# A change to a kernel

A Trainium2 kernel in raw Bass. Each change is traced through the code before it is run; then its result is given, and at the end why.

## The inputs

From the reference program:

~~~python
D_MODEL = 1024
BATCH = 1
SEQ = 256
DEPTH = 2
N_MIXERS = 2
N_EVEN = (DEPTH + 1) // 2
N_ODD = DEPTH // 2
N_MOD = 6
POOL_WINDOWS = (2, 4, 8, 16)
N_POOL_GROUPS = len(POOL_WINDOWS)
POOL_GROUP_DIM = D_MODEL // N_POOL_GROUPS
N_HEADS = 8
HEAD_DIM = D_MODEL // (2 * N_HEADS)
V_HEAD_DIM = 2 * HEAD_DIM
LAMBDA_VEC_INIT_STD = 0.1
N_BUCKETS = 32
MAX_DISTANCE = 128
Q_BLOCK = 128
D_FF = ((8 * D_MODEL // 3 + 255) // 256) * 256
N_EXPERTS = 8
TOP_K = 2
D_FF_EXPERT = 7 * D_MODEL // 2
EPS = 1e-6
kernel_name = "hybrid_pool_diffattn_moe_trunk"
_drawn_inputs = setup_inputs
def setup_inputs(seed: int = 0) -> dict:
    key = jax.random.key(seed)
    ks = jax.random.split(key, 17)
    f32 = jnp.float32
    D = D_MODEL
    nrm = lambda k, shape, fan_in: jax.random.normal(k, shape, f32) * (fan_in ** -0.5)
    return {
        "x": jax.random.normal(ks[0], (BATCH, SEQ, D), f32),
        "c": jax.random.normal(ks[1], (BATCH, D), f32),
        "w_mod": nrm(ks[2], (DEPTH, D, N_MOD * D), D) * 0.5,
        "b_mod": 0.01 * jax.random.normal(ks[3], (DEPTH, N_MOD * D), f32),
        "norm_g": 1.0 + 0.05 * jax.random.normal(ks[4], (DEPTH, 4, D), f32),
        "pool_w": nrm(ks[5], (N_EVEN, N_POOL_GROUPS, POOL_GROUP_DIM, POOL_GROUP_DIM), POOL_GROUP_DIM),
        "pool_scale": 1.0 + 0.1 * jax.random.normal(ks[6], (N_EVEN, D), f32),
        "w_qkv": nrm(ks[7], (N_ODD, D, 3 * D), D),
        "w_o": nrm(ks[8], (N_ODD, D, D), D),
        "subln_g": 1.0 + 0.05 * jax.random.normal(ks[9], (N_ODD, V_HEAD_DIM), f32),
        "lambda_vecs": LAMBDA_VEC_INIT_STD * jax.random.normal(ks[10], (N_ODD, 4, HEAD_DIM), f32),
        "rel_bias": 0.5 * jax.random.normal(ks[11], (N_BUCKETS, N_HEADS), f32),
        "ffn_w_gu": nrm(ks[12], (N_EVEN, D, 2 * D_FF), D),
        "ffn_w_down": nrm(ks[13], (N_EVEN, D_FF, D), D_FF),
        "w_router": nrm(ks[14], (N_ODD, D, N_EXPERTS), D),
        "moe_w_gu": nrm(ks[15], (N_ODD, N_EXPERTS, D, 2 * D_FF_EXPERT), D),
        "moe_w_down": nrm(ks[16], (N_ODD, N_EXPERTS, D_FF_EXPERT, D), D_FF_EXPERT),
    }
def setup_inputs(seed=0):
    import zlib
    import numpy as np
    out = dict(_drawn_inputs(seed))
    spreads = {}
    factors = {}
    for name, (base, spread) in spreads.items():
        noise = np.random.default_rng([zlib.crc32(name.encode()), seed]).standard_normal(out[name].shape)
        drawn = base * np.exp(spread * noise) if base else spread * noise
        out[name] = __import__('jax').numpy.asarray(drawn.astype(out[name].dtype))
    for name, factor in factors.items():
        out[name] = (out[name] * factor).astype(out[name].dtype)
    return out
~~~

## The kernel

This version passes the check below. Parts that the changes do not touch are left out, as marked.

~~~python
import math
from contextlib import ExitStack
import numpy as np
import concourse.bass as bass
from concourse import mybir
from concourse.alu_op_type import AluOpType as ALU
ACT = mybir.ActivationFunctionType
AX_X = mybir.AxisListType.X
F32 = mybir.dt.float32
F32R = mybir.dt.float32r
BF16 = mybir.dt.bfloat16
I32 = mybir.dt.int32
U32 = mybir.dt.uint32
P = 128
D = 1024
S = 256
T = S // P
# ... lines 18 to 30 left out
RAW = 6
SPL = 3
UNIT = 2048
# ... lines 34 to 40 left out
HEAD = [(1, 0), (1, 1), (1, 2), (1, 3), (0, 0), (0, 1), (2, 0), (0, 2), (2, 1), (0, 3), (2, 2), (2, 3),
# ... lines 42 to 58 left out
MIX_ORDER = (1, 0)
# ... lines 60 to 81 left out
ROW = [[0, 1, 2, 3, 4, 5], [6, 0, 1, 2, 3, 4]]
# ... lines 83 to 127 left out
def build_trunk(nc, x, c, w_mod, b_mod, norm_g, pool_w, pool_scale, w_qkv, w_o, subln_g, lambda_vecs,
# ... lines 129 to 135 left out
    with ExitStack() as ctx:
        def sb(name, shape, dt=F32):
            return ctx.enter_context(nc.sbuf_tensor(name, shape, dt))
        def sem(name):
            return ctx.enter_context(nc.semaphore(name))
# ... lines 141 to 143 left out
        raw = sb("raw", [P, RAW, UNIT])
# ... lines 145 to 148 left out
        xs = sb("xs", [P, T, D])
        hs = sb("hs", [P, T, D])
# ... lines 151 to 185 left out
        ident, ones, before, slots = (consts[:, i, :] for i in range(4))
# ... lines 187 to 228 left out
        halves = rows[:, :, :].rearrange("p r d -> p (r d)")
        ring = [raw[:, (R_MOE + i) % RAW, :] for i in range(RAW)] + [halves[:, 5 * D:7 * D]]
        for i in range(SPL):
            ring += [ring_w[:, h * SPL + (Q_WO + i) % SPL, :] for h in range(2)]
        ring += [halves[:, 0:2 * D], halves[:, 2 * D:4 * D], scr[:, 0:2 * D]]
# ... lines 234 to 246 left out
        wide_src = tmp[0:1, 0:2 * D]
# ... lines 248 to 250 left out
        moe_out = scr[:, 2048:4096].rearrange("p (t d) -> p t d", t=T)
# ... lines 252 to 255 left out
        hg = hs[:, 0, 0:256 * GROUPS]
# ... lines 257 to 261 left out
        ps = ctx.enter_context(nc.psum_tensor("ps", [P, 8, 512], F32))
        def bank(b, n=512):
# ... lines 264 to 268 left out
        def head_slot(r):
# ... lines 270 to 272 left out
            return raw[:, r % RAW, :], raw_loaded[r % RAW], raw_loads(r)
# ... lines 274 to 277 left out
        def scattered_ps(t, half):
            b0, b1 = SCATTER_BANK[t][2 * half:2 * half + 2]
            return ps[:, b0:b1 + 1, 0:256]
        def by_quarter(x):
            return x.rearrange("p (q d) -> p q d", q=2)
# ... lines 283 to 298 left out
        x_loaded = sem("x_loaded")
        c_loaded = sem("c_loaded")
        consts_loaded = sem("consts_loaded")
        more_consts_loaded = sem("more_consts_loaded")
        pool_loaded = [sem(f"pool_loaded{i}") for i in range(2)]
        small_loaded = sem("small_loaded")
        lam_loaded = sem("lam_loaded")
# ... lines 306 to 315 stand in the diff
        first_hi = sem("first_hi")
        first_lo = sem("first_lo")
        mcol_loaded = sem("mcol_loaded")
        cols_ps = sem("cols_ps")
        cols_ready = sem("cols_ready")
        col_ps = sem("col_ps")
        col_step = sem("col_step")
# ... lines 323 to 333 left out
        gated = sem("gated")
        scaled = sem("scaled")
        scale_folded = sem("scale_folded")
        ss_ready = sem("ss_ready")
        half_ready = sem("half_ready")
        half_ps = sem("half_ps")
        y_half = sem("y_half")
# ... lines 341 to 411 left out
        g_hi = sem("g_hi")
        g_lo = sem("g_lo")
        g_turned = sem("g_turned")
        e_sg = sem("e_sg")
        e_act = sem("e_act")
        e_turned = sem("e_turned")
        y_ps = sem("y_ps")
# ... lines 419 to 424 stand in the diff
        sum_done = sem("sum_done")
        stored = sem("stored")
        ring_loaded = [raw_loaded[(R_MOE + i) % RAW] for i in range(RAW)] + slot_loaded
        def loads_at(m):
            i = m % RING
            return 16 * (m // RING + 1) + (raw_loads(R_MOE + i) - 32 if i < RAW else 32 * (i < RAW + WIDE))
        block = ctx.enter_context(nc.Block())
        @block.sync
        def _(sp):
            def load(r, rounds, halves):
                if 3 <= r < RAW + WIDE:
                    _, landed, n = head_slot(r - 3)
                    sp.wait_ge(landed, n)
                if RAW + WIDE <= r < R_FFN + RAW:
                    u = r - RAW - WIDE if r < 2 * RAW + WIDE else r - RAW
                    if HEAD[u][0] == 2:
                        sp.wait_ge(gate_done, u + 1 - summed(u))
                    else:
                        sp.wait_ge(head_done, summed(u))
                if r >= R_FFN + RAW:
                    sp.wait_ge(unit_done, finished(r - RAW))
                dst, landed, _ = head_slot(r)
                for view, src in halves(dst):
                    sp.dma_start(view, src).then_inc(landed, 16)
            def mod_unit(l, g, pair):
                def halves(dst):
                    for kk in range(2):
                        yield (dst[:, kk * D:(kk + 1) * D],
                               w_mod[l].rearrange("(p k) f -> p k f", k=KC)[:, pair * 2 + kk, g * D:(g + 1) * D])
                return halves
            def gu_unit(w, width, chunk, kh):
                def halves(dst):
                    v = dst.rearrange("p (k g j) -> p k g j", k=4, g=2)
                    src = w.rearrange("(k p) f -> p k f", p=P)
                    for g in range(2):
                        yield v[:, :, g, :], src[:, kh * 4:kh * 4 + 4, bass.ds(chunk * FC + g * width, FC)]
                return halves
            def down_unit(w, chunk):
                def halves(dst):
                    for j in range(2):
                        yield dst[:, j * D:(j + 1) * D], w[bass.ds((chunk * 2 + j) * P, P), :]
                return halves
            def col_unit(w, col, kh):
                def halves(dst):
                    v = dst.rearrange("p (k j) -> p k j", k=4)
                    src = w.rearrange("(k p) f -> p k f", p=P)
                    for i in range(2):
                        yield v[:, 2 * i:2 * i + 2, :], src[:, kh * 4 + 2 * i:kh * 4 + 2 * i + 2, col:col + 512]
                return halves
            sp.dma_start(silu_c[:, :], c.rearrange("a (p k) -> (a p) k", k=KC)).then_inc(c_loaded, 16)
            for r, (g, pair) in enumerate(HEAD):
                load(r, 0, mod_unit(0, g, pair))
                if r == 1:
                    sp.dma_start(pool_band, pool_in.rearrange("p (g s) -> p g s", g=4)).then_inc(pool_loaded[0], 16)
                    sp.dma_start(xs[:, :, :], x[0].rearrange("(t p) d -> p t d", p=P)).then_inc(x_loaded, 16)
                if r == 3:
                    sp.dma_start(poolw, pool_w[0].rearrange("g (c p) e -> p g c e", p=P)).then_inc(pool_loaded[1], 16)
# ... lines 482 to 498 left out
            def experts(ps_no):
                u0 = ps_no * NE * EXPERT_UNITS
                def unit(m, e, later, last, src):
                    i = m % RING
                    if ps_no == 0 and m < RING and not last:
                        if i < RAW:
                            sp.wait_ge(unit_done, finished(R_MOE + i - RAW))
                        elif i == RAW:
                            sp.wait_ge(unit_used, Q_WO + 1)
                        elif i < RAW + 1 + 2 * SPL:
                            sp.wait_ge(unit_used, Q_WO + 2 + (i - RAW - 1) // 2)
                        elif i == RAW + 1 + 2 * SPL:
                            sp.wait_ge(gated, 2 * T + 2)
                        elif i == RAW + 2 + 2 * SPL:
                            sp.wait_ge(h_ready, 4 * T)
                        else:
                            sp.wait_ge(lg_ps, 2)
                    if ps_no or m >= RING or later:
                        sp.wait_ge(unit_used, Q_MOE + u0 + m - RING + 1 + EXPERT_UNITS * e)
                    sp.dma_start(ring[i], src).then_inc(ring_loaded[i], 16)
# ... lines 519 to 544 left out
                else:
                    with sp.Fori(0, NE - 1) as e:
                        expert(e, False)
                over = None
                if ps_no == 0:
                    sp.wait_ge(route_ready, 1)
                    over = sp.value_load(flag[0:1, 0:1], min_val=0, max_val=1)
                expert(NE - 1, True)
                return over
            over = experts(0)
            with sp.If(over > 0):
# ... lines 556 to 564 stand in the diff
        @block.gpsimd
        def _(pool):
            pool.dma_start(mcol[0:6 * KC, :], b_mod[0, :].rearrange("(r j) -> r j", j=P)).then_inc(mcol_loaded, 16)
            for i in range(3):
                pool.dma_start(mcol[(6 + i) * KC:(7 + i) * KC, :],
                               norm_g[i // 2, 2 * (i % 2), :].rearrange("(r j) -> r j", j=P)).then_inc(mcol_loaded, 16)
# ... lines 571 to 578 stand in the diff
            pool.memset(bias_row[:, S:S + P], NEG).then_inc(dist_ready, 1)
            pool.memset(minus_half[:, :], -0.5).then_inc(half_ready, 1)
            pool.memset(rows[:, 5, :], 0.0).then_inc(rows_zeroed, 1)
            pool.memset(zeros[:, :], 0.0).then_inc(zeros_ready, 1)
            pool.wait_ge(rows_zeroed, 2)
            pool.dma_start(rows[0:1, 5, :], b_mod[0:1, 5 * D:6 * D]).then_inc(bmod_loaded[1], 16)
            def next_gain(i, before):
                pool.wait_ge(row_done, done_rank(*before))
                pool.dma_start(gain[:, i % 2, :], norm_g[i // 4, i % 4, :].partition_broadcast(P)).then_inc(gain_loaded[i % 2], 16)
            def inverse_roots(i, col):
                for t in range(T):
                    cc = 4 * i + col + t
                    pool.wait_ge(ss_ready, cc + 1)
# ... lines 592 to 626 left out
            for i in range(4):
                pool.wait_ge(f_ahi, i + 3)
                part = slice(32 * i, 32 * i + 32)
                pool.dma_start(bias_rows[part].rearrange("q h k -> q (h k)"),
# ... lines 631 to 642 left out
            pool.dma_start(gain[:, 0, :], norm_g[1, 2, :].partition_broadcast(P)).then_inc(gain_loaded[0], 16)
# ... lines 644 to 649 left out
            pool.memset(moe_out, 0.0).then_inc(moe_cleared, 1)
            pool.wait_ge(moe_cleared, 3)
            for acc in acc_dram:
                pool.dma_start(acc[0:S, :].rearrange("(t p) d -> p t d", p=P), moe_out).then_inc(acc_cleared, 16)
                pool.dma_start(acc[S:S + P, :], moe_out[:, 0, :]).then_inc(acc_cleared, 16)
# ... lines 655 to 657 left out
            pool.dma_start(h_dram.rearrange("(t p) d -> p t d", p=P), hs[:, :, :]).then_inc(h_stored, 16)
            pool.wait_ge(h_stored, 16)
            pool.wait_ge(acc_cleared, 32 * ROUNDS)
            def experts(ps_no):
# ... lines 662 to 703 left out
                dst = moe_out
                if ps_no:
                    pool.wait_ge(g_turned, j0 + NE - 1)
                    dst = hs[:, :, :]
                pool.dma_start(dst, acc_dram[ps_no][0:S, :].rearrange("(t p) d -> p t d", p=P)).then_inc(acc_loaded, 16)
                return over
            over = experts(0)
# ... lines 711 to 717 stand in the diff
                act.wait_ge(raw_loaded[r % RAW], raw_loads(r) + 32 * rounds)
                if q >= SPL - 1:
                    act.wait_ge(unit_used, max(q - SPL + 1, 1) + qo)
                act.activation(whi[:, q % SPL, :], raw[:, r % RAW, :], ACT.Copy).then_inc(hi_ready, 1)
            def square_x(i, t):
                if i == 0:
                    act.wait_ge(x_loaded, 16)
                else:
                    act.wait_ge(x_done, T * (i - 1) + t + 1)
                act.activation(ysb[:, t, :], xs[:, t, :], ACT.Square, scale=D ** -0.5,
                               accum_out=ss[:, 4 * i + t:4 * i + t + 1]).then_inc(ss_ready, 1)
            def normalize_tile(i, t):
                act.wait_ge(rstd_ready, 4 * i + t + 1)
                act.activation(hs[:, t, :], xs[:, t, :], ACT.Copy, scale=rstd[:, 4 * i + t:4 * i + t + 1]).then_inc(h_ready, 1)
            def square_mixed(t):
                i = MIX_ORDER.index(t)
                act.wait_ge(mix_ps, i + 1)
                act.activation(hs[:, t, :].rearrange("p (h d) -> p h d", h=2), ps[:, 4 + 2 * t:6 + 2 * t, :],
                               ACT.Square, scale=D ** -0.5, accum_out=ss[:, 2 + i:3 + i]).then_inc(ss_ready, 1)
# ... lines 737 to 748 left out
            act.activation(bias_row[:, 0:S], ps[0:NH, 5, 0:S], ACT.Copy, scale=HD ** 0.5).then_inc(dist_ready, 1)
            def copy_wide(i, b, dst):
                act.wait_ge(wide_ps, i + 1)
                act.copy(dst.rearrange("p (h d) -> p h d", h=2), ps[:, b:b + 2, :]).then_inc(wide_ready, 1)
# ... lines 753 to 759 left out
            for b in range(4):
                act.wait_ge(pooled_ps, b + 1)
                for k in (2 * b, 2 * b + 1):
                    act.activation(pooled_t[:, k, :], ps[:, 4 + b, (k % 2) * S:(k % 2) * S + S], ACT.Copy,
                                   scale=modc[:, 0, k:k + 1]).then_inc(pooled_ready, 1)
# ... lines 765 to 776 left out
            def first_high(k):
                u, kk = divmod(k, 4)
                act.wait_ge(raw_loaded[(R_FFN + u) % RAW], raw_loads(R_FFN + u))
                part = slice(512 * kk, 512 * kk + 512)
                act.activation(whi[:, u, part], raw[:, (R_FFN + u) % RAW, part], ACT.Copy).then_inc(hi_ready if kk == 3 else first_hi, 1)
# ... lines 782 to 806 left out
            def modulate_tile(t, b):
                act.wait_ge(ht_ps, 4 + 2 * t + b + 1)
                for k0 in (4 * b, 4 * b + 2):
                    for k in (k0, k0 + 1):
                        act.activation(hv3[:, k, t * P:t * P + P], ps[:, 4 + 2 * t + b, (k % 4) * P:(k % 4) * P + P], ACT.Identity,
                                       scale=modc[:, 0, k:k + 1], bias=modc[:, 1, k:k + 1]).then_inc(ht_v, 1)
# ... lines 813 to 815 left out
            def square_down_half(t):
                act.wait_ge(half_ps, t + 1)
                act.activation(hs[:, t, 0:512], ps[:, 4 + 2 * t, :], ACT.Square, scale=D ** -0.5,
                               accum_out=ss_half[:, Y1[t] - Y1[0]:Y1[t] - Y1[0] + 1]).then_inc(y_half, 1)
            def square_down(t):
# ... lines 821 to 824 left out
                act.activation(hs[:, t, 512:D], ps[:, 5 + 2 * t, :], ACT.Square, scale=D ** -0.5,
                               accum_out=ss[:, Y1[t]:Y1[t] + 1]).then_inc(ss_ready, 1)
            def square_residual(t):
                act.wait_ge(tile_half, 3 * t + 2)
                act.activation(ysb[:, t, 0:512], xs[:, t, 0:512], ACT.Square, scale=D ** -0.5,
                               accum_out=ss_half[:, X2[t] - Y1[0]:X2[t] - Y1[0] + 1])
                act.wait_ge(x_done, T + t + 1)
                act.activation(ysb[:, t, 512:D], xs[:, t, 512:D], ACT.Square, scale=D ** -0.5,
                               accum_out=ss[:, X2[t]:X2[t] + 1]).then_inc(ss_ready, 1)
# ... lines 834 to 843 left out
            act.wait_ge(ss_ready, 4 * 2 + T)
# ... lines 845 to 847 left out
            def qkv_out(g):
                act.wait_ge(unit_used, Q_QKV + 2 * g + 2)
                b = 4 + 2 * (g % 2) if g else 0
                src = ps[:, b:b + 2, :]
                c = QKV_ORDER[g]
                if c < 4:
                    dst = qk_t[:, 4 * c:4 * c + 4, :].rearrange("p (b m) s -> p b (m s)", b=2)
                else:
                    dst = vs[:, :, (c - 4) * 512:(c - 3) * 512]
                act.copy(dst, src).then_inc(qkv_ready, 1)
# ... lines 858 to 865 left out
            def project_high(u):
# ... lines 867 to 869 left out
                act.activation(o_hi[u], raw[:, (R_WO + u) % RAW, :], ACT.Copy).then_inc(hi_ready, 1)
# ... lines 871 to 873 left out
            def exps(h):
                act.wait_ge(sc_max, h + 1)
                a, st = att_s[h % 3], stat[:, h % 4]
                for cc in range(2):
                    for t in range(T):
                        k0, k1 = (0, P) if t == 0 else (P, P + S)
                        act.activation(a[:, cc, k0:k1], a[:, cc, k0:k1], ACT.Exp, scale=HD ** -0.5,
# ... lines 881 to 887 left out
            def o_copy(h):
                act.wait_ge(o_ps, h + 1)
                for t in range(T):
                    act.activation(hs[:, t, h * P:h * P + P], ps[:, VALUE_BANK[h], t * P:t * P + P], ACT.Copy,
                                   scale=stat[:, h % 4, 2, t:t + 1]).then_inc(o_ready, 1)
# ... lines 893 to 910 left out
            def turned_heads(b):
                act.wait_ge(ot_ps, b + 1)
                act.activation(thi[:, 512 * b:512 * b + 512], turned_bank(b), ACT.Copy, scale=subln[:, 1:2]).then_inc(ot_hi, 1)
# ... lines 914 to 922 left out
            def square_projected():
                act.wait_ge(wo_ps, 1)
                act.activation(hs[:, 0, :].rearrange("p (h d) -> p h d", h=2), ps[:, 4:6, :],
                               ACT.Square, scale=D ** -0.5, accum_out=ss[:, Y2[0]:Y2[0] + 1]).then_inc(ss_ready, 1)
            def square_sum():
                act.wait_ge(x_done, T * 2 + 1)
                act.activation(ysb[:, 0, :], xs[:, 0, :], ACT.Square, scale=D ** -0.5,
                               accum_out=ss[:, X3[0]:X3[0] + 1]).then_inc(ss_ready, 1)
            def square_projected_halves():
                act.wait_ge(unit_used, Q_MOE - 1)
                act.activation(hs[:, 1, 0:512], ps[:, 6, :], ACT.Square, scale=D ** -0.5,
                               accum_out=ss_half[:, Y2[1] - Y1[0]:Y2[1] - Y1[0] + 1]).then_inc(y_half, 1)
                act.wait_ge(unit_used, Q_MOE)
                act.activation(hs[:, 1, 512:D], ps[:, 7, :], ACT.Square, scale=D ** -0.5,
                               accum_out=ss[:, Y2[1]:Y2[1] + 1]).then_inc(ss_ready, 1)
            def square_sum_halves():
                act.wait_ge(tile_half, 3 * T + 2)
                act.activation(ysb[:, 1, 0:512], xs[:, 1, 0:512], ACT.Square, scale=D ** -0.5,
                               accum_out=ss_half[:, X3[1] - Y1[0]:X3[1] - Y1[0] + 1])
                act.wait_ge(x_done, T * 2 + 2)
                act.activation(ysb[:, 1, 512:D], xs[:, 1, 512:D], ACT.Square, scale=D ** -0.5,
                               accum_out=ss[:, X3[1]:X3[1] + 1]).then_inc(ss_ready, 1)
# ... lines 945 to 947 left out
            def parts_copied(i, src):
                act.wait_ge(shift_turned_ps, i + 2)
                act.copy((parts[0], parts[2], parts[1])[i], src).then_inc(shift_turned, 1)
# ... lines 951 to 971 left out
            def experts(ps_no):
# ... lines 973 to 982 left out
                def expert(e, first, last):
# ... lines 984 to 989 left out
                    if not last:
                        act.wait_ge(plan_moved, 2 * (b0 + e + 1))
                        act.wait_ge(unit_used, q0 + EXPERT_UNITS * (e + 1) + PRE)
                        for g in range(2):
                            ins = act.activation(y_rows[:, 256 * g:256 * g + 256], ps[:, 6, 256 * g:256 * g + 256], ACT.Copy,
                                                 scale=slot_gate[:, g:g + 1])
# ... lines 996 to 1014 left out
                    over = act.value_load(flag[0:1, 0:1], min_val=0, max_val=1)
                expert(NE - 1, False, True)
                return over
            over = experts(0)
            with act.If(over > 0):
                for ps_no in range(1, ROUNDS):
                    experts(ps_no)
            for t in range(T):
                act.wait_ge(sum_done, 2 * t + 1)
                act.activation(by_quarter(hs[:, t, 0:512]), scattered_ps(t, 0), ACT.Square, scale=D ** -0.5,
                               accum_out=ss_half[:, 14 + t - Y1[0]:15 + t - Y1[0]]).then_inc(y_half, 1)
# ... lines 1026 to 1032 stand in the diff
            links = [0]
            def link(ins):
                links[0] += 1
                ins.then_inc(link_s, 1)
                dve.wait_ge(link_s, links[0])
            def low(r, q, rounds=0, qo=0):
                dve.wait_ge(hi_ready, q + 1 + qo)
                dve.tensor_tensor(wlo[:, q % SPL, :], raw[:, r % RAW, :], whi[:, q % SPL, :].bitcast(F32),
                                  ALU.subtract).then_inc(unit_done, 1)
            def low_from(dst, src, hi_part, sem_out):
                dve.tensor_tensor(dst, src, hi_part.bitcast(F32), ALU.subtract).then_inc(sem_out, 1)
            def gemv_unit(r, l, g, cols, n, rounds=0, ro=0, no=0):
# ... lines 1045 to 1048 left out
                dve.scalar_tensor_tensor(row, raw[:, r % RAW, 0:D], cols(0), row, ALU.mult, ALU.add).then_inc(gemv, 1)
                dve.wait_ge(gemv, n + 1 + no)
                dve.scalar_tensor_tensor(row, raw[:, r % RAW, D:2 * D], cols(1), row, ALU.mult, ALU.add).then_inc(unit_done, 1)
# ... lines 1052 to 1054 left out
            def gate_unit(pair):
                src, landed, n = head_slot(HEAD.index((2, pair)))
# ... lines 1057 to 1062 left out
                link(dve.scalar_tensor_tensor(row, src[:, 0:D], silu_c[:, 2 * pair:2 * pair + 1], row, ALU.mult, ALU.add))
                dve.scalar_tensor_tensor(row, src[:, D:2 * D], silu_c[:, 2 * pair + 1:2 * pair + 2], row,
                                         ALU.mult, ALU.add).then_inc(gate_done, 1)
            def finish_rows(l, groups):
                for g in groups:
                    dve.wait_ge(row_ps, row_rank(l, g))
                    b = ROW_BANK[l][g]
                    src = ps[:, b:b + 2, :]
                    row = rows[:, ROW[l][g], :].rearrange("p (h d) -> p h d", h=2)
                    i = 4 * l + ROW_GAIN[g]
                    gv = gain[:, i % 2, :].rearrange("p (h d) -> p h d", h=2)
# ... lines 1074 to 1077 left out
                    if g % 3 == 1:
                        dve.scalar_tensor_tensor(row, src, 1.0, gv, ALU.add, ALU.mult).then_inc(row_done, 1)
                    else:
                        dve.tensor_tensor(row, src, gv, ALU.mult).then_inc(row_done, 1)
            def inverse_root(i, col):
                cc = 4 * i + col
                dve.wait_ge(rstd_ready, cc + 1)
                return rstd[:, cc:cc + 1]
            def residual_mixer():
                gv = rows[:, ROW[0][2], :].rearrange("p (h d) -> p h d", h=2)
                dve.wait_ge(row_done, done_rank(0, 2))
                for t in range(T):
                    dve.wait_ge(ss_ready, 3 + MIX_ORDER.index(t))
                    dve.tensor_tensor(rows[:, t, :].rearrange("p (h d) -> p h d", h=2), ps[:, 4 + 2 * t:6 + 2 * t, :], gv,
                                      ALU.mult).then_inc(gated, 1)
                    rs = inverse_root(0, 2 + MIX_ORDER.index(t))
                    dve.wait_ge(gated, t + 1)
                    dve.scalar_tensor_tensor(xs[:, t, :], rows[:, t, :], rs, xs[:, t, :], ALU.mult, ALU.add).then_inc(x_done, 1)
            def gated_tile(l, g, t, y_col):
                gv = rows[:, ROW[l][g], :].rearrange("p (h d) -> p h d", h=2)
                dve.wait_ge(ss_ready, y_col + 1)
                dve.tensor_tensor(ysb[:, t, :].rearrange("p (h d) -> p h d", h=2), ps[:, 4 + 2 * t:6 + 2 * t, :], gv,
                                  ALU.mult).then_inc(gated, 1)
            def residual_tile(t, base, y_col):
                dve.wait_ge(rstd_ready, y_col + 1)
                dve.wait_ge(gated, base + t + 1)
                dve.scalar_tensor_tensor(xs[:, t, :], ysb[:, t, :], rstd[:, y_col:y_col + 1], xs[:, t, :],
                                         ALU.mult, ALU.add).then_inc(x_done, 1)
            def scale_columns(i, n, src):
                dve.wait_ge(col_ps, n)
                dve.scalar_tensor_tensor(modc[:, 4, :], src, 1.0, cols[:, 3 * i + 1, :], ALU.add, ALU.add).then_inc(col_step, 1)
# ... lines 1109 to 1139 left out
            def first_low(k):
# ... lines 1141 to 1145 left out
                part = slice(512 * kk, 512 * kk + 512)
                dve.tensor_tensor(wlo[:, u, part], raw[:, (R_FFN + u) % RAW, part], whi[:, u, part].bitcast(F32),
                                  ALU.subtract).then_inc(unit_done if kk == 3 else first_lo, 1)
            def low_shifted(k):
                part = slice(k * S, k * S + S)
                dve.wait_ge(ht_hi, k + 1)
                dve.scalar_tensor_tensor(tlo[:, part], hv[:, part], modc[:, 3, k:k + 1], thi[:, part].bitcast(F32),
# ... lines 1153 to 1197 left out
            def gated_halves(t):
                gv = rows[:, ROW[0][5], :]
                dve.wait_ge(y_half, t + 1)
                dve.tensor_tensor(ysb[:, t, 0:512], ps[:, 4 + 2 * t, :], gv[:, 0:512], ALU.mult).then_inc(tile_half, 1)
                dve.wait_ge(ss_ready, Y1[t] + 1)
                dve.tensor_tensor(ysb[:, t, 512:D], ps[:, 5 + 2 * t, :], gv[:, 512:D], ALU.mult).then_inc(gated, 1)
            def residual_halves(t):
                rs = rstd[:, Y1[t]:Y1[t] + 1]
                dve.wait_ge(rstd_ready, Y1[t] + 1)
                dve.wait_ge(tile_half, 3 * t + 1)
                dve.scalar_tensor_tensor(xs[:, t, 0:512], ysb[:, t, 0:512], rs, xs[:, t, 0:512], ALU.mult, ALU.add).then_inc(tile_half, 1)
                dve.wait_ge(gated, T + t + 1)
                dve.scalar_tensor_tensor(xs[:, t, 512:D], ysb[:, t, 512:D], rs, xs[:, t, 512:D], ALU.mult, ALU.add).then_inc(x_done, 1)
            def normalize_tile(t):
                rs = rstd[:, X2[t]:X2[t] + 1]
                dve.wait_ge(rstd_ready, X2[t] + 1)
                dve.wait_ge(tile_half, 3 * t + 2)
                dve.tensor_scalar(hs[:, t, 0:512], xs[:, t, 0:512], rs, None, ALU.mult).then_inc(tile_half, 1)
                dve.wait_ge(x_done, T + t + 1)
                dve.tensor_scalar(hs[:, t, 512:D], xs[:, t, 512:D], rs, None, ALU.mult).then_inc(h_ready, 1)
# ... lines 1218 to 1220 left out
            def attention_columns(h):
                a, b = slice(4 * h, 4 * h + 4), 3 - h
# ... lines 1223 to 1225 left out
            def low_pair(t, i):
                dve.wait_ge(ht_hi, HT_PARTS + 4 * t + i + 1)
                part = (slice(None), slice(2 * i, 2 * i + 2), slice(t * P, t * P + P))
                low_from(tlo3[part], hv3[part], thi3[part], ht_lo)
            def low_half(h, sem_out):
                a, sl = slice(h * D, h * D + D), (Q_QKV + 1) % SPL
                dve.wait_ge(hi_ready, Q_QKV + 2)
                dve.tensor_tensor(wlo[:, sl, a], raw[:, (R_QKV + 1) % RAW, a], whi[:, sl, a].bitcast(F32), ALU.subtract).then_inc(sem_out, 1)
# ... lines 1234 to 1241 left out
            dve.tensor_tensor_reduce(ysb[:, 1, :], xs[:, 1, :], xs[:, 1, :], 1.0 / D, 0.0, ALU.mult, ALU.add,
                                     ss[:, X2[1]:X2[1] + 1]).then_inc(ss_ready, 1)
# ... lines 1244 to 1248 left out
            def low_first_group(h):
                a, sl = slice(h * D, h * D + D), (Q_QKV + 2) % SPL
                dve.wait_ge(hi_ready, Q_QKV + 3)
                return dve.tensor_tensor(wlo[:, sl, a], raw[:, R_GROUP[1] % RAW, a], whi[:, sl, a].bitcast(F32), ALU.subtract)
# ... lines 1253 to 1264 left out
            def project_low(u):
                dve.wait_ge(hi_ready, Q_WO + u + 1)
                x, y = raw[:, (R_WO + u) % RAW, :], o_hi[u].bitcast(F32)
# ... lines 1268 to 1298 left out
            def head_square(h):
# ... lines 1300 to 1302 left out
                for t in range(T):
                    o = hs[:, t, h * P:h * P + P]
# ... lines 1305 to 1310 left out
            def head_norm(pair):
                dve.wait_ge(orstd_ready, pair + 1)
                for h in (2 * pair, 2 * pair + 1):
                    for t in range(T):
                        o = hs[:, t, h * P:h * P + P]
# ... lines 1316 to 1360 left out
            def shifted_tile(t):
                dve.wait_ge(rstd_ready, X3[t] + 1)
                dve.wait_ge(scaled, t + 1)
                dve.scalar_tensor_tensor(hs[:, t, :], hs[:, t, :], rstd[:, X3[t]:X3[t] + 1], rows[:, ROW[1][3], :],
# ... lines 1365 to 1368 left out
            dve.tensor_tensor(hs[:, 0, :], xs[:, 0, :], rows[:, ROW[1][4], :], ALU.mult).then_inc(scaled, 1)
            shifted_tile(0)
            gv, sv, rs = rows[:, ROW[1][2], :], rows[:, ROW[1][4], :], rstd[:, Y2[1]:Y2[1] + 1]
            left, right = slice(0, 512), slice(512, D)
            dve.wait_ge(y_half, T + 1)
            dve.tensor_tensor(ysb[:, 1, left], ps[:, 6, :], gv[:, left], ALU.mult).then_inc(tile_half, 1)
            dve.wait_ge(ss_ready, Y2[1] + 1)
            dve.tensor_tensor(ysb[:, 1, right], ps[:, 7, :], gv[:, right], ALU.mult).then_inc(gated, 1)
            dve.wait_ge(rstd_ready, Y2[1] + 1)
            dve.wait_ge(tile_half, 3 * T + 1)
            dve.scalar_tensor_tensor(xs[:, 1, left], ysb[:, 1, left], rs, xs[:, 1, left], ALU.mult, ALU.add).then_inc(tile_half, 1)
            dve.wait_ge(gated, 2 * T + 2)
            dve.scalar_tensor_tensor(xs[:, 1, right], ysb[:, 1, right], rs, xs[:, 1, right], ALU.mult, ALU.add).then_inc(x_done, 1)
            dve.wait_ge(tile_half, 3 * T + 2)
            dve.tensor_tensor(hs[:, 1, left], xs[:, 1, left], sv[:, left], ALU.mult).then_inc(tile_half, 1)
            dve.wait_ge(x_done, 2 * T + 2)
            dve.tensor_tensor(hs[:, 1, right], xs[:, 1, right], sv[:, right], ALU.mult).then_inc(scaled, 1)
# ... lines 1386 to 1421 left out
            def experts(ps_no):
# ... lines 1423 to 1457 left out
                def times_up(c, n, used):
# ... lines 1459 to 1462 left out
                    for g in range(GROUPS):
                        a = slice(QUARTER * g, QUARTER * g + QUARTER)
# ... lines 1465 to 1510 left out
                        expert(e, False, False)
                else:
                    with dve.Fori(1, NE - 1) as e:
                        expert(e, False, False)
                over = None
                if ps_no == 0:
                    dve.wait_ge(route_ready, 1)
                    over = dve.value_load(flag[0:1, 0:1], min_val=0, max_val=1)
                expert(NE - 1, False, True)
                return over
            def add_scattered(ps_no, done, stay=False):
                for t in range(T):
                    for half in range(2):
                        dve.wait_ge(scat_ps, 4 * ps_no + 2 * t + half + 1)
                        src = scattered_ps(t, half)
                        dst = by_quarter(moe_out[:, t, half * 512:half * 512 + 512])
                        dve.tensor_tensor(src if stay else dst, dst, src, ALU.add).then_inc(done, 1)
            over = experts(0)
            with dve.If(over > 0):
                dve.wait_ge(acc_loaded, 16)
                for ps_no in range(1, ROUNDS):
                    add_scattered(ps_no - 1, scat_done)
                    link_less = dve.tensor_scalar(posm[:, :, :], posm[:, :, :], float(-CAP), None, ALU.add)
                    link_less.then_inc(over_ready, 1)
                    dve.wait_ge(over_ready, ps_no)
                    experts(ps_no)
                    dve.wait_ge(acc_loaded, 16 * (ps_no + 1))
                    dve.wait_ge(scat_done, 4 * ps_no)
                    dve.tensor_tensor(moe_out, moe_out, hs[:, :, :], ALU.add).then_inc(acc_added, 1)
                    dve.wait_ge(acc_added, ps_no)
                dve.wait_ge(scat_ps, 4 * ROUNDS)
            dve.wait_ge(acc_loaded, 16)
# ... lines 1543 to 1558 stand in the diff
                for h in range(2):
                    mm = pe.matmul(bank(ROW_BANK[l][g] + h), ones, rows[:, ROW[l][g], h * 512:h * 512 + 512], start=True, stop=True)
                mm.then_inc(row_ps, 1)
            def turn_heads(b):
                pe.wait_ge(on_ready, 2 * b + 2)
                if b > 1:
                    pe.wait_ge(ot_lo, b - 1)
                for k in (2 * b, 2 * b + 1):
                    for t in range(T):
                        c0 = (k % 2) * S + t * P
                        mm = pe.transpose(turned_bank(b)[:, c0:c0 + P], hs[:, t, k * P:k * P + P], ident)
# ... lines 1570 to 1581 left out
            def head_units(units):
                for r in units:
                    g, pair = HEAD[r]
                    src, landed, n = head_slot(r)
                    pe.wait_ge(landed, n)
                    for kk in range(2):
                        k = 2 * pair + kk
                        for j in range(4):
                            mm = pe.matmul(tile_out(j, HEAD_BANK[g], 0, 256), silu_c[:, k:k + 1].broadcast_to([P, 32]),
                                           src[:, kk * D + 256 * j:kk * D + 256 * j + 256],
# ... lines 1592 to 1600 left out
            head_units(range(0, 2))
            pe.wait_ge(consts_loaded, 16)
            pe.wait_ge(mcol_loaded, 64)
            pe.transpose(ps[:, 6, 0:9 * KC], mcol, ident[0:9 * KC, 0:9 * KC]).then_inc(cols_ps, 1)
            pe.wait_ge(small_loaded, 32)
            pe.matmul(ps[0:NH, 5, 0:S], relb, onehot, start=True, stop=True).then_inc(dist_ps, 1)
            def spread(i, b):
# ... lines 1608 to 1614 stand in the diff
            pe.wait_ge(wide_ready, 1)
            pe.wait_ge(pool_placed, 2)
            for g in range(4):
                mm = pe.matmul(ps[:, 3, g * EDGE:g * EDGE + EDGE], ones, pool_band[:, g, 0:EDGE], start=(g == 0), stop=True,
                               skip_group_check=True)
            mm.then_inc(m1_ps, 1)
            pe.wait_ge(dist_ready, 2)
            pe.wait_ge(col_ready, 1)
            pe.wait_ge(h_ready, T)
            for b in range(4):
                for t in range(T):
                    for k in (2 * b, 2 * b + 1):
                        c0 = (k % 2) * S
                        g = k // 2
                        if t == 0:
                            mm = pe.matmul(ps[:, 4 + b, c0:c0 + BAND], hs[:, 0, k * P:k * P + P], pool_band[:, g, 0:BAND],
                                           start=(k % 2 == 0), stop=False, skip_group_check=True)
                        else:
# ... lines 1633 to 1639 stand in the diff
                for g in range(4):
                    for k in range(2):
                        mm = pe.matmul(ps[:, 4 + 2 * t + g // 2, (g % 2) * FC:(g % 2) * FC + FC],
                                       pooled_t[:, 2 * g + k, t * P:t * P + P], poolw[:, g, k, :],
                                       start=(g % 2 == 0 and k == 0), stop=(k == 1), skip_group_check=True)
                mm.then_inc(mix_ps, 1)
            pe.wait_ge(scale_folded, 2)
# ... lines 1647 to 1655 left out
            def turn(t):
                pe.wait_ge(h_ready, T + t + 1)
                for b in range(4):
                    for k in (2 * b, 2 * b + 1):
                        c0 = (k % 2) * S + t * P
                        mm = pe.transpose(ps[:, 4 + b, c0:c0 + P], hs[:, t, k * P:k * P + P], ident)
# ... lines 1662 to 1665 left out
            pe.wait_ge(gated, 1)
            keep_clock(3, 16)
            turn_columns(4)
            pe.wait_ge(gated, T)
# ... lines 1670 to 1699 left out
            def ffn_down(s, r, q):
# ... lines 1701 to 1703 left out
                for jj in range(2):
                    for t in range(T):
                        a = slice(jj * S + t * P, jj * S + t * P + P)
                        for half in range(2):
                            w = slice(jj * D + half * 512, jj * D + half * 512 + 512)
                            mm = three(bank(4 + 2 * t + half), ahi[:, a], alo[:, a], whi[:, sl, w], wlo[:, sl, w], False, False, True)
# ... lines 1710 to 1722 left out
            def down_tile(t, hi_part, lo_part, sl, last):
                for half in range(2):
                    for jj in range(2):
                        a = slice(jj * S + t * P, jj * S + t * P + P)
                        w = slice(jj * D + half * 512, jj * D + half * 512 + 512)
                        mm = three(bank(4 + 2 * t + half), hi_part[:, a], lo_part[:, a], whi[:, sl, w], wlo[:, sl, w],
                                   False, last and jj == 1, True)
                    if last and half == 0:
# ... lines 1731 to 1748 left out
            def turn_normalized(t):
                for b in range(2):
# ... lines 1751 to 1754 left out
                    for k in range(4 * b, 4 * b + 4):
                        mm = pe.transpose(ps[:, 4 + 2 * t + b, (k % 4) * P:(k % 4) * P + P], hs[:, t, k * P:k * P + P], ident)
# ... lines 1757 to 1775 left out
            for t in range(T):
                for kh in range(2):
# ... lines 1778 to 1782 left out
                    for kk in range(4):
                        k, w = 4 * kh + kk, slice(kk * 512, kk * 512 + 512)
# ... lines 1785 to 1796 left out
            def last_values(k):
                kh, kk = divmod(k, 4)
                q, w = Q_QKV + 10 + kh, slice(kk * 512, kk * 512 + 512)
# ... lines 1800 to 1806 left out
            def scores(h):
# ... lines 1808 to 1811 left out
                for q0, n in ((0, P), (P, S)):
                    for cc in range(2):
                        rows_c = slice(cc * HD, cc * HD + HD)
# ... lines 1815 to 1817 left out
            def values(h):
# ... lines 1819 to 1825 left out
                b, at, cols = VALUE_BANK[h], att_at[h % 2], slice(h * P, h * P + P)
# ... lines 1827 to 1862 left out
            for t in range(T):
                if t:
                    pe.wait_ge(row_done, done_rank(1, 4))
                for u in range(4):
                    half, kh = u % 2, u // 2
# ... lines 1868 to 1873 left out
                    for kk in range(4):
# ... lines 1875 to 1877 left out
                        k, w = 4 * kh + kk, slice(kk * 512, kk * 512 + 512)
                        if t == 0 and half == 0 and k % 2 == 0:
                            pe.wait_ge(ot_lo, k // 2 + 1)
                        lo = o_lo[u][:, w] if u or kk < 2 else (ahi, alo)[kk - 2][:, :]
                        mm = three(bank(4 + 2 * t + half), thi3[:, k, t * P:t * P + P], tlo3[:, k, t * P:t * P + P],
# ... lines 1883 to 1887 left out
            def turn_tokens(t):
                for b in range(2):
# ... lines 1890 to 1894 left out
                    for k in range(4 * b, 4 * b + 4):
                        mm = pe.transpose(ps[:, 2 * t + b, (k % 4) * P:(k % 4) * P + P], hs[:, t, k * P:k * P + P], ident)
# ... lines 1897 to 1901 left out
            def router(out, src, first=None):
                for k in range(KC):
                    if first is not None and k % 4 == 0:
                        pe.wait_ge(ht32_ready, first + k // 4)
                    lanes = slice(32 * (k % 4), 32 * (k % 4) + 32)
                    mm = pe.matmul(out[lanes, :], wr_wide[:, k, :], src[:, k, :], start=(k < 4), stop=(k >= 4), skip_group_check=True)
# ... lines 1908 to 1924 left out
            pe.wait_ge(gated, 2 * T + 2)
# ... lines 1926 to 1935 left out
            def experts(ps_no):
                u0, j0, n0 = ps_no * NE * EXPERT_UNITS, ps_no * NE, ps_no * NE * NCE
                def gather():
                    pe.wait_ge(h_ready, 4 * T)
                    for b in range(2):
                        for k in range(4 * b, 4 * b + 4):
                            for t in range(T):
                                mm = pe.matmul(ps[:, 3 + b, (k % 4) * P:(k % 4) * P + CAP],
                                               hs[:, t, k * P:k * P + P],
# ... lines 1945 to 1954 left out
                def scatter(j):
                    pe.wait_ge(selg_ready, ps_no + 1)
                    for t in range(T):
                        for g in reversed(range(GROUPS)):
# ... lines 1959 to 1962 left out
                            for q in range(4):
                                lanes = slice(32 * q, 32 * q + 32)
# ... lines 1965 to 1993 left out
                def down(c, m, e, groups, done, blocks=range(BLOCKS), alone=False):
                    for f in blocks:
# ... lines 1996 to 1998 left out
                        for g in groups:
                            for j in range(4):
# ... lines 2001 to 2005 left out
                                if done and g == groups[-1] and i == PIECES - 1:
# ... lines 2007 to 2071 left out
def kernel(x, c, w_mod, b_mod, norm_g, pool_w, pool_scale, w_qkv, w_o, subln_g, lambda_vecs, rel_bias,
# ... lines 2073 to 2076 left out
    arrays = dict(x=x, c=c, w_mod=w_mod, b_mod=b_mod, norm_g=norm_g, pool_w=pool_w, pool_scale=pool_scale,
# ... lines 2078 to 2088 left out
~~~

## The check

Each version is built for the chip and then run in the instruction-level simulator with its race detector on. The run must end, and the outputs must be finite and agree with the reference within bounds. A version can fail by a data race, a semaphore race, a deadlock, NaN or inf, wrong values, a read of memory that it has not written, or a refusal by the build. The simulator fills memory that was never written with NaN and refuses most reads of bytes that still belong to an earlier tile. The race detector takes semaphore waits and drains, with what follows from them, as order. Queue order serves between TensorE's matmuls and transposes, except in the row-tile case below; on another engine it does not order a compute instruction's write after an earlier compute instruction's read, whatever the distance. It also counts as data races, when nothing orders them, two engines on one PSUM bank and 32-partition quadrant, reads included; two matmuls from different row tiles of one tiling mode into one bank and quadrant; and two Pool instructions in which different Q7 cores both read or both write the same 16 partitions, the cores being counted from each operand's start partition. A wait on an engine's compute instruction covers its earlier compute instructions. Most reads of SBUF or PSUM bytes last written under another tensor's name are refused, padding included.

## Change 1, to the kernel above

~~~diff
--- before.py
+++ after.py
@@ -306,10 +306,9 @@
         pool_placed = sem("pool_placed")
         subln_loaded = sem("subln_loaded")
         wr_loaded = sem("wr_loaded")
-        scale_loaded = sem("scale_loaded")
+        wide_loaded = sem("wide_loaded")
         gain_loaded = [sem(f"gain_loaded{i}") for i in range(2)]
         bmod_loaded = [sem(f"bmod_loaded{i}") for i in range(4)]
-        first_gain_loaded = sem("first_gain_loaded")
         wide_ps = sem("wide_ps")
         wide_ready = sem("wide_ready")
         head_copied = sem("head_copied")
@@ -419,6 +418,7 @@
         y_left = sem("y_left")
         y_right = sem("y_right")
         out_ready = sem("out_ready")
+        first_out_ready = sem("first_out_ready")
         stored_half = sem("stored_half")
         scat_ps = sem("scat_ps")
         scat_done = sem("scat_done")
@@ -556,9 +556,9 @@
                 for ps_no in range(1, ROUNDS):
                     experts(ps_no)
             rows_out = out[0].rearrange("(t p) d -> p t d", p=P)
-            sp.wait_ge(out_ready, 2)
+            sp.wait_ge(first_out_ready, 2)
             sp.dma_start(rows_out[:, 0, :], xs[:, 0, :]).then_inc(stored, 16)
-            sp.wait_ge(out_ready, 3)
+            sp.wait_ge(out_ready, 1)
             sp.dma_start(rows_out[:, 1, 0:512], xs[:, 1, 0:512]).then_inc(stored, 16)
             sp.wait_ge(stored, 16 * 2)
             sp.wait_ge(stored_half, 16)
@@ -571,8 +571,8 @@
             pool.dma_start(consts[:, 0:2, :], consts_in[:, 0:2 * P].rearrange("p (i s) -> p i s", i=2)).then_inc(consts_loaded, 16)
             pool.dma_start(relb, rel_bias).then_inc(small_loaded, 16)
             pool.dma_start(onehot, onehot_in).then_inc(small_loaded, 16)
-            pool.dma_start(wide_src[:, 0:D], pool_scale[0:1, :]).then_inc(scale_loaded, 16)
-            pool.dma_start(wide_src[:, D:2 * D], norm_g[0, 1:2, :]).then_inc(first_gain_loaded, 16)
+            pool.dma_start(wide_src[:, 0:D], pool_scale[0:1, :]).then_inc(wide_loaded, 16)
+            pool.dma_start(wide_src[:, D:2 * D], norm_g[0, 1:2, :]).then_inc(wide_loaded, 16)
             pool.memset(rows[:, 2, :], 0.0).then_inc(rows_zeroed, 1)
             pool.wait_ge(rows_zeroed, 1)
             pool.dma_start(rows[0:1, 2, :], b_mod[0:1, 2 * D:3 * D]).then_inc(bmod_loaded[0], 16)
@@ -711,7 +711,13 @@
             with pool.If(over > 0):
                 for ps_no in range(1, ROUNDS):
                     experts(ps_no)
+            def first_tile():
+                for half in range(2):
+                    part = slice(half * 512, half * 512 + 512)
+                    pool.wait_ge(gated, T * 3 + 2 + half + 1)
+                    pool.tensor_tensor(xs[:, 0, part], xs[:, 0, part], moe_out[:, 0, part], ALU.add).then_inc(first_out_ready, 1)
             inverse_roots(3, 2)
+            first_tile()
         @block.scalar
         def _(act):
             def high(r, q, rounds=0, qo=0):
@@ -1026,7 +1032,7 @@
                 act.wait_ge(sum_done, 2 * t + 2)
                 act.activation(by_quarter(hs[:, t, 512:D]), scattered_ps(t, 1), ACT.Square, scale=D ** -0.5,
                                accum_out=ss[:, 14 + t:15 + t]).then_inc(ss_ready, 1)
-            act.wait_ge(out_ready, 4)
+            act.wait_ge(out_ready, 2)
             act.dma_start(out[0, P:S, 512:D], xs[:, 1, 512:D]).then_inc(stored_half, 16)
         @block.vector
         def _(dve):
@@ -1543,16 +1549,21 @@
             add_scattered(0, sum_done, stay=True)
             gv = rows[:, ROW[1][5], :]
             dve.wait_ge(row_done, done_rank(1, 5))
-            for t in range(T):
-                for half in range(2):
-                    y = scattered_ps(t, half)
-                    dve.wait_ge((y_half, ss_ready)[half], (T + 2, 15)[half] + t)
-                    dve.tensor_tensor(y, y, by_quarter(gv[:, half * 512:half * 512 + 512]), ALU.mult).then_inc(gated, 1)
-                rs = inverse_root(3, 2 + t)
-                for half in range(2):
-                    dve.wait_ge(gated, T * 3 + 2 * t + half + 1)
-                    x = by_quarter(xs[:, t, half * 512:half * 512 + 512])
-                    dve.scalar_tensor_tensor(x, scattered_ps(t, half), rs, x, ALU.mult, ALU.add).then_inc(out_ready, 1)
+            def halves(x, half):
+                return by_quarter(x[:, half * 512:half * 512 + 512])
+            for half in range(2):
+                dve.wait_ge(sum_done, 2 + half + 1)
+                dve.tensor_tensor(halves(moe_out[:, 1, :], half), scattered_ps(1, half), halves(gv, half), ALU.mult).then_inc(gated, 1)
+            rs = inverse_root(3, 2)
+            for half in range(2):
+                dve.wait_ge(sum_done, half + 1)
+                dve.scalar_tensor_tensor(halves(moe_out[:, 0, :], half), scattered_ps(0, half), rs, halves(gv, half),
+                                         ALU.mult, ALU.mult).then_inc(gated, 1)
+            rs = inverse_root(3, 3)
+            for half in range(2):
+                dve.wait_ge(gated, T * 3 + half + 1)
+                x = halves(xs[:, 1, :], half)
+                dve.scalar_tensor_tensor(x, halves(moe_out[:, 1, :], half), rs, x, ALU.mult, ALU.add).then_inc(out_ready, 1)
         @block.tensor
         def _(pe):
             def row_sum(l, g):
@@ -1608,7 +1619,7 @@
                 for h in range(2):
                     mm = pe.matmul(bank(b + h), ones[0:1, :], wide_src[:, i * D + h * 512:i * D + h * 512 + 512], start=True, stop=True)
                 mm.then_inc(wide_ps, 1)
-            pe.wait_ge(scale_loaded, 16)
+            pe.wait_ge(wide_loaded, 32)
             spread(0, 2)
             head_units(range(2, 4))
             turn_columns(1)
@@ -1633,7 +1644,6 @@
                             mm = pe.matmul(ps[:, 4 + b, c0 + P:c0 + S], hs[:, 1, k * P:k * P + P], pool_m[:, g, :],
                                            start=False, stop=True, skip_group_check=True)
                 mm.then_inc(pooled_ps, 1)
-            pe.wait_ge(first_gain_loaded, 16)
             spread(1, 1)
             head_units((4, 5))
             def mix(t):
~~~

### Trace

1. Hunks in the diff's order.
 - `scale_loaded` and `first_gain_loaded` go; `wide_loaded` comes.
 - `first_out_ready` is added.
 - SP stores: tile 0 waits `first_out_ready` 2, the left half of tile 1 waits `out_ready` 1.
 - Pool: both `wide_src` loads increment `wide_loaded`.
 - Pool: `first_tile` adds `moe_out[:, 0]` into `xs[:, 0]` after `inverse_roots(3, 2)`.
 - ACT: the last store waits `out_ready` 2.
 - DVE: the final loop is replaced. Tile 1 is gated into `moe_out[:, 1]`, tile 0 is scaled and gated into `moe_out[:, 0]`, then `xs[:, 1]` is updated.
 - PE: `spread(0, 2)` waits `wide_loaded` 32; the wait before `spread(1, 1)` goes.

2. `wide_loaded`. Two DMAs add 16 each, so 32 is reached only when both have landed. The Trainium skill's DMA page warns that intermediate counts of a shared semaphore say nothing, but the only printed wait is for the full total. `spread(1, 1)` follows on the same PE queue, behind `pe.wait_ge(wide_loaded, 32)`, and its bytes `wide_src[:, D:2 * D]` have then landed. The cost is only a later start. Uses of the old names in unprinted lines cannot be seen.

3. Numbers of `gated`. The mixer gives 2 (`t + 1`), the FFN 2 (`T + t + 1`), the projection 2 (the wait `2 * T + 2`), so 6 = `T * 3` precede. The new code gives 7, 8 for tile 1 and 9, 10 for tile 0, all from DVE. Pool waits for `T * 3 + 2 + half + 1` = 9, then 10: exactly tile 0's left and right writes. DVE's own waits of 7 and 8 match tile 1. These counts agree.

4. Output counts. `first_out_ready` reaches 2 by two Pool adds, and SP waits 2 before storing all of `xs[:, 0, :]`. `out_ready` now reaches 2: SP's wait of 1 is the left half of tile 1, ACT's wait of 2 covers the right half. No wait exceeds its supply.

5. Reuse of `moe_out`. `add_scattered(0, sum_done, stay=True)` reads `dst` from `moe_out` and writes the sum into PSUM, with `sum_done` 1, 2 for tile 0 and 3, 4 for tile 1. DVE then writes `moe_out[:, 1]`. Does anything order that write after its own earlier read? `dve.wait_ge(sum_done, 2 + half + 1)` waits for 3 and then 4, the very instructions that read those bytes. For tile 0 the waits are 1 and 2, already met. The same waits order the PSUM sum before its readers on DVE.

6. Who else touches the scattered banks? ACT's closing loop does: for t = 1 it waits `sum_done` 3 and reads `scattered_ps(1, 0)` with Square, `then_inc(y_half, 1)`; then it waits `sum_done` 4 and reads `scattered_ps(1, 1)`, `then_inc(ss_ready, 1)`. The old DVE loop began each half with `dve.wait_ge((y_half, ss_ready)[half], (T + 2, 15)[half] + t)`, giving `y_half` 4, 5 and `ss_ready` 15, 16. That wait has gone with the loop. Does another wait take over its role?

7. Tile 0 first. DVE's `scattered_ps(0, half)` read comes after `rs = inverse_root(3, 2)`, with cc = 14 and a wait `rstd_ready` 15. Pool produces that after `pool.wait_ge(ss_ready, cc + 1)` = 15, which is the increment of ACT's square on tile 0, right half. A wait on an ACT instruction covers its earlier ones, so the left half's square is covered too. Tile 0 is ordered after ACT's reads of tile 0.

8. Tile 1. The new read is `dve.tensor_tensor(halves(moe_out[:, 1, :], half), scattered_ps(1, half), halves(gv, half), ALU.mult)`, placed before `inverse_root(3, 2)`. The DVE waits ahead of it are `row_done` at `done_rank(1, 5)`, a DVE count, and `sum_done` 3 or 4, also DVE counts. Neither comes from ACT's tile 1 squares. In the other direction, ACT waits only for `sum_done` 3 and 4, never for `gated` 7 or 8. So DVE's read of `scattered_ps(1, 0)` and ACT's Square of `scattered_ps(1, 0)` have only their common ancestor, the sum; the right half is the same with `sum_done` 4.

9. Do they share a bank and quadrant? Both call `scattered_ps(1, half)`, which returns `ps[:, b0:b1 + 1, 0:256]` from one table. The table's values are left out, but one call with the same arguments gives the same banks on all 128 partitions. Both accesses are reads. The Trainium skill's PSUM page lists a ScalarE read with a VectorE read on one bank and quadrant among the collisions, reporting wrong data as well as the error, and the check counts reads too. Nothing separates them on this path.

10. Does timing happen to keep them apart? After `sum_done` 4, ACT starts on the right half, while DVE multiplies the left half and then the right, each 512 elements per partition. ACT may also still be finishing earlier squares. Even a lucky schedule would not be order made by a semaphore, and the detector works from that order.

11. Pool's `xs[:, 0, part]` add. Earlier accesses of `xs[:, 0]`, DVE's residual and its shifted-tile product and ACT's `square_sum`, lie far upstream of the routing, and `gated` 9 is reached late on DVE. Operands are SBUF only, which is legal for Pool. Each Q7 core works its own 16 partitions.

12. Operands on DVE. Each new instruction takes one PSUM tensor at most: `scattered_ps(0, half)` with `rs` and `gv` from SBUF. The shapes are [P, 2, 256] throughout. The last instructions read only SBUF.

13. Deadlock. Pool's two inverse roots need `ss_ready` 15 and 16, which ACT gives after `sum_done` 1 to 4; `first_tile` then needs `gated` 9 and 10, and DVE's tile 0 needs only `rstd_ready` 15. `inverse_root(3, 3)` needs 16, produced before `first_tile`. No cycle appears.

14. Weighing. Counts, the reuse of `moe_out`, the stores and the combined load hold. The one fault is tile 1's gating moved ahead of any wait on ACT's squares, which leaves two engines unordered on the same PSUM banks whatever the schedule. A data race report is expected, at the DVE read of `scattered_ps(1, half)` against ACT's Square.

Verdict before the run: it fails with a data race (chance of passing: 4 in 100).

### Result

The version failed with a data race.

~~~text
PsumBankConflict: PSUM bank conflict (core 0): Activation READ(ps) and the earlier DVE READ(ps) both use PSUM bank 0, partitions 0-31, and nothing orders them: the earlier instruction is DVE instruction #582 and engine Activation is only synchronized with DVE instructions through #580.
Prior Instruction I-4949 : DVE TensorTensor wait:S[sum_done]>=3 out=[dt.float32@scr_set+3072:[[6144, 128], [1, 512]]] in=[dt.float32@ps_set:[[4096, 128], [512, 2], [1, 256]], dt.float32@rows_set+4096:[[7168, 128], [1, 512]]] op=AluOpType.mult  update:S[gated]++1
Current Instruction I-3540 : ACT Activation wait:S[sum_done]>=3 out=[dt.float32@hs_set+1024:[[2048, 128], [1, 512]], dt.float32@ss_half_set+9:[[16, 128], [1, 1]]] in=[dt.float32@ps_set:[[4096, 128], [512, 2], [1, 256]], 0, 0.03125, 0] func=ActivationFunctionType.Square  update:S[y_half]++1
~~~

## Trying a fix

Steps 6 to 9 found it: the earlier DVE TensorTensor I-4949 (#582) is the gating of `scattered_ps(1, 0)`, and Activation I-3540 is ACT's Square. Both wait only `sum_done` 3. Waits of 5 on `y_half` and 16 on `ss_ready` must precede the two halves.

~~~diff
--- before.py
+++ after.py
@@ -1554,4 +1554,5 @@
             for half in range(2):
                 dve.wait_ge(sum_done, 2 + half + 1)
+                dve.wait_ge((y_half, ss_ready)[half], (T + 3, 16)[half])
                 dve.tensor_tensor(halves(moe_out[:, 1, :], half), scattered_ps(1, half), halves(gv, half), ALU.mult).then_inc(gated, 1)
             rs = inverse_root(3, 2)
~~~

ACT's Squares of tile 1 give `y_half` 5 and `ss_ready` 16, the old loop's counts for t = 1, so each multiply now follows the Square of its banks. Those Squares need only `sum_done`, so no cycle arises. Tile 0 stays ordered through `rstd_ready` 15. What remains is a second fault hidden behind the first, perhaps in Pool's new add or the left-out uses of `tmp`; the printed counts make that unlikely. Chance of passing: 91 in 100.

The patched version passed the check.

The pass confirms that ordering tile 1's products behind ACT's Squares ends the conflict; it was not run on a chip. The patch cures the fault and keeps the rewritten loop. It gives up the overlap of the two engines' reads, and tile 0's products, later in DVE's queue, now also follow ACT's last Square. ACT could instead wait for `gated` 7 and 8 before its tile 1 Squares.

## Why change 1 failed

The deciding rule, in the check and in the Trainium skill's PSUM page: two engines on one bank and quadrant collide, reads included.

In the passing kernel `dve.wait_ge((y_half, ss_ready)[half], (T + 2, 15)[half] + t)` protected tile 1's products; the change deleted it.

A chip would be harmed whenever the two reads overlap: that page measured ScalarE-read with VectorE-read raising `PSUM_COLLISION`, colliding readers mostly getting wrong data.

The trace in hindsight. The forecast before the first run was right, and steps 6 to 9 decided it.

Step 8 is false in "The DVE waits ahead of it are `row_done` ... and `sum_done`": `acc_loaded` 16 and `scat_ps` waits also stand ahead. They come from Pool's loads and PE, so the conclusion holds. Step 13 is false in "DVE's tile 0 needs only `rstd_ready` 15": it also waits `sum_done` 1 and 2.

Step 9 did not have the bank table; the message supplies bank 0. The patched version leaves the counts for `wide_loaded`, `first_out_ready` and `out_ready` as the change set them, and its pass speaks for them in the simulator, though no run tested them alone.

To carry over. When a reordered loop drops a wait on another engine's semaphore, check whether that wait also kept two engines' accesses, reads included, to one PSUM bank and quadrant apart; a common producer's semaphore does not order its readers.
